# A change to a kernel

A Trainium2 kernel in raw Bass. Each change is traced through the code before it is run; then its result is given, and at the end why.

## The inputs

From the reference program:

~~~python
D_MODEL = 2048
BATCH = 1
SEQ = 256
DEPTH = 1
DEC_BATCH = 8
DEC_SEQ = 1
PAST_LEN = 2048
PAGE_SIZE = 128
EPS = 1e-6
MIX_WIDTH = D_MODEL
GLA_WIDTH = MIX_WIDTH // 2
GDN_WIDTH = MIX_WIDTH - GLA_WIDTH
GLA_HEADS = 4
GLA_DV = GLA_WIDTH // GLA_HEADS
GLA_DK = GLA_DV // 2
GLA_KW = GLA_HEADS * GLA_DK
GLA_GATE_RANK = 16
GLA_GATE_TEMP = 16.0
GDN_HEADS = 8
GDN_DV = GDN_WIDTH // GDN_HEADS
GDN_DK = GDN_DV
GDN_KW = GDN_HEADS * GDN_DK
GDN_VW = GDN_HEADS * GDN_DV
GDN_CONV_DIM = 2 * GDN_KW + GDN_VW
CONV_W = 4
CHUNK = 64
N_MEM = 256
XA_HEADS = 4
XA_HD = D_MODEL // XA_HEADS
D_FF = ((8 * D_MODEL + 767) // 768) * 256
IN_SIZES = (GLA_KW, GLA_KW, GLA_WIDTH, GLA_WIDTH, GLA_GATE_RANK, GDN_CONV_DIM, GDN_VW, GDN_HEADS, GDN_HEADS)
IN_COLS = sum(IN_SIZES)
kernel_name = "hybrid_gla_gdn_memory_decoder"
~~~

The reference program's inputs, by name, type and shape:

~~~text
x_prompt: float32 [1, 256, 2048]
x_sample: float32 [8, 1, 2048]
mem_prompt: float32 [1, 256, 2048]
cache_mem_k: float32 [1, 8, 256, 4, 512]
cache_mem_v: float32 [1, 8, 256, 4, 512]
state_gla: float32 [1, 8, 4, 128, 256]
state_gdn: float32 [1, 8, 8, 128, 128]
state_conv: float32 [1, 8, 3, 3072]
g_mix: float32 [1, 2048]
w_in: float32 [1, 2048, 7200]
gla_w_gate2: float32 [1, 16, 512]
gla_b_gate: float32 [1, 512]
gla_g_out: float32 [1, 256]
gdn_conv_w: float32 [1, 4, 3072]
gdn_a_log: float32 [1, 8]
gdn_dt_bias: float32 [1, 8]
gdn_g_out: float32 [1, 128]
w_out: float32 [1, 2048, 2048]
g_xattn: float32 [1, 2048]
g_mem: float32 [1, 2048]
xa_w_q: float32 [1, 2048, 2048]
xa_w_k: float32 [1, 2048, 2048]
xa_w_v: float32 [1, 2048, 2048]
xa_w_o: float32 [1, 2048, 2048]
g_ffn: float32 [1, 2048]
ffn_w_gate: float32 [1, 2048, 5632]
ffn_w_up: float32 [1, 2048, 5632]
ffn_w_down: float32 [1, 5632, 2048]
g_final: float32 [2048]
~~~

## The kernel

This version passes the check below. Parts that the changes do not touch are left out, as marked.

~~~python
from contextlib import ExitStack
import concourse.bass as bass
from concourse import mybir
F32 = mybir.dt.float32
R32 = mybir.dt.float32r
U32 = mybir.dt.uint32
ACT = mybir.ActivationFunctionType
ALU = mybir.AluOpType
AX_X = mybir.AxisListType.X
ds = bass.ds
P = 128
D = 2048
KT = D // P
T = 256
NB = 8
TT = T + NB
# ... lines 17 to 19 left out
HB = 8
RANK = 16
CT = 3 * HB
CW = 4
# ... lines 24 to 30 left out
XH, XD = 4, 512
NM = 256
# ... lines 33 to 35 left out
GAIN_MIX, GAIN_X, GAIN_MEM, GAIN_FFN, GAIN_FINAL, GAIN_GATE_B, GAIN_GLA, GAIN_GDN = 0, 16, 32, 48, 64, 80, 84, 86
LEVELS = 8
SQUARE_LEVELS = 5
# ... lines 39 to 45 left out
LO_CREDIT = 4
# ... lines 47 to 50 left out
ACC_CREDIT = 4
class Phase:
    def __init__(self, name, slots, k, s0, u0, t0):
        self.name, self.slots, self.k, self.s0, self.u0, self.t0 = name, slots, k, s0, u0, t0
        self.down = k == DK_
        self.wide = name in ("mem_k", "mem_v")
        self.loops = slots // 2
        self.narrow = self.down or name == "gu1"
        self.per = 2 if self.down else 4
        self.cols = TT
# ... lines 61 to 72 left out
def build(nc, a, o):
    PH = plan()
    LAST = PH["dn1"]
    with ExitStack() as ctx:
        def sem(name):
            return ctx.enter_context(nc.semaphore(name))
        base = (nc.sbuf_base + 31) // 32 * 32
        class Here:
            at = base
        def place(name, shape, dt, at=None):
            n = 4
            for d in shape[1:]:
                n *= d
            if at is None:
                at = Here.at
                Here.at += (n + 31) // 32 * 32
            return nc.alloc_sbuf_tensor_at(name, shape, dt, offset=at)
        cols = place("cols", [P, 87], F32)
        CONVW0 = Here.at
        convw = place("convw", [P, CW * CT], F32)
        ident = place("ident", [P, P], F32)
        ones = place("ones", [P, P], F32)
        tri = place("tri", [P, P], F32)
        LEVELS0 = Here.at
        levels = place("levels", [P, LEVELS, P], F32)
# ... lines 98 to 101 left out
        sq = place("sq", [P, 2, TT], F32)
        SSQ0 = Here.at
        ssq = place("ssq", [P, TT], F32)
# ... lines 105 to 108 left out
        C0 = Here.at
        w_hi = [place(f"w_hi{b}", [P, KT, P], R32) for b in range(2)]
        w_lo = [place(f"w_lo{b}", [P, KT, P], R32) for b in range(2)]
        A0 = Here.at
        act_hi = place("act_hi", [P, KT, TT], R32)
        act_lo = place("act_lo", [P, KT, TT], R32)
        M0 = Here.at
        cv = place("cv", [P, CT, TT], F32)
        gla = place("gla", [P, 32, TT], F32)
        S0 = Here.at
        strip = place("strip", [P, TT], F32)
        tail = place("tail", [P, 11, CT], F32)
        pre = place("pre", [P, 2, CW - 1 + TT], F32)
        G0 = Here.at
        cst = place("cst", [P, CT, 3 * NB], F32)
        cacc = place("cacc", [P, 2, TT], F32)
        B0 = Here.at
        xrows = place("xrows", [P, NC, D], F32, M0)
        xsrow = place("xsrow", [NB, D], F32, M0 + 16384)
        grows = place("grows", [87, P], F32, C0)
        cwrows = place("cwrows", [CW * CT, P], F32, C0 + 512)
        crows = place("crows", [3 * NB, CT * P], F32, C0 + 1024)
        UNIT = 16 * P * 4
        gE = [place(f"gE{b}", [P, GH, T], F32, C0 + 4096 * b) for b in range(2)]
        gst = place("gst", [P, NB, GH, GDV], F32, C0 + UNIT)
        A1 = C0 + UNIT + 32768
        gq = [place(f"gq{b}", [P, GH, T], F32, A1 + 8192 * b) for b in range(2)]
        gk = [place(f"gk{b}", [P, GH, T], F32, A1 + 8192 * b + 4096) for b in range(2)]
        gb = place("gb", [P, GH, T], F32, A1 + 16384)
        gsc = place("gsc", [P, GH * NC, P], F32, A1 + 20480)
# ... lines 139 to 146 left out
        tails = place("tails", [4 * CT, 3, P], F32, B0 + 10496)
# ... lines 148 to 218 left out
        yrows = place("yrows", [P, NC, D], F32, F0 + 24 * TT)
        ysrow = place("ysrow", [NB, D], F32, C0)
        piece = place("piece", [P, 1024], F32, F0 + 24 * TT + 8 * D)
        piece_row = place("piece_row", [P, 1024], F32, F0 + 24 * TT + 8 * D + 4096)
        new_rows = nc.dram_tensor("new_rows", [2 * NB, 1024], F32, kind="Internal").ap()
        ps = ctx.enter_context(nc.psum_tensor("ps", [P, 8, 512], F32))
        W4 = 4
        raw_landed = [sem(f"raw_landed{b}") for b in range(2)]
        hi_split = sem("hi_split")
        lo_split = sem("lo_split")
        units_done = sem("units_done")
        acc_free = sem("acc_free")
        rows_landed = sem("rows_landed")
        crows_landed = sem("crows_landed")
        xrows_landed = sem("xrows_landed")
        mrows_landed = sem("mrows_landed")
        consts_ready = sem("consts_ready")
        cols_turned = sem("cols_turned")
        cols_ready = sem("cols_ready")
        x_turned = sem("x_turned")
        x_ready = sem("x_ready")
        x_split = sem("x_split")
        pool_order = sem("pool_order")
        sq_ready = sem("sq_ready")
        ssq_zero = sem("ssq_zero")
        m_taken = sem("m_taken")
        x_taken = sem("x_taken")
# ... lines 246 to 268 left out
        ssq_ready = sem("ssq_ready")
        sum_ready = sem("sum_ready")
# ... lines 271 to 293 left out
        def pool_link(pool, ins):
            Count.pool += 1
            ins.then_inc(pool_order, 1)
            pool.wait_ge(pool_order, Count.pool)
# ... lines 298 to 311 left out
        def load(sp, ph, i, j):
            s = ph.s0 + 2 * i + j
            r = (ph.s0 + j) % 2
            sp.wait_ge(lo_split, 2 * s + 1)
            if ph.name == "strip":
                parts = [(raw[:, r, :, 0:32], kview(wi, 0, KT, COL_CODE, 32)),
                         (raw[:, r, :, 32:P], kview(wi, 0, KT, IN_COLS - 96, 96))]
            elif ph.name in ("gu0", "gu1"):
                c0 = (i * 2 + j) * P + (HALF_K * P if ph.name == "gu1" else 0)
                parts = [(raw[:, r, :, 0:P], kview(wg, 0, KT, c0, P)), (raw[:, r, :, P:2 * P], kview(wu, 0, KT, c0, P))]
            elif ph.wide:
                w = xk if ph.name == "mem_k" else xv
                parts = [(wide(raw[:, r, :, :])[:, 4 * m:4 * m + 4, :], kview(w, 8 * j + 4 * m, 4, i * 512, 512))
                         for m in range(2)]
            elif ph.down:
                k0 = (HALF_K if ph.name == "dn1" else 0) + j * DK_
                c0 = i * 256
                parts = [(raw[:, r, 0:6, :], kview(wd, k0, 6, c0, 256)),
                         (raw[:, r, 6:DK_, :], kview(wd, k0 + 6, DK_ - 6, c0, 256))]
            else:
                w = {"gdn": wi, "gla": wi, "r": wi, "z": wi, "w_out": wo, "x_q": xq, "x_o": xo}[ph.name]
                c0 = i * 512 + j * 256 + {"gdn": COL_GDN, "r": COL_R, "z": COL_Z}.get(ph.name, 0)
                parts = [(raw[:, r, 8 * m:8 * m + 8, :], kview(w, 8 * m, 8, c0, 256)) for m in range(2)]
            for dst, src in parts:
                sp.dma_start(dst, src).then_inc(raw_landed[r], 16)
        def load_part(sp, j, m):
# ... lines 338 to 340 left out
            if m:
                sp.wait_ge(lo_split, 2 * s + 1)
# ... lines 343 to 346 left out
        def split_hi(act, ph, i, u):
            r, landed, half, b, n = unit_of(ph, i, u)
# ... lines 349 to 352 left out
        def split_lo(dve, ph, i, u):
            r, landed, half, b, n = unit_of(ph, i, u)
# ... lines 355 to 357 left out
        def products(pe, ph, i, u, hi, lo, k0=0):
            b, n = (ph.u0 + u) % 2, ph.u0 + 4 * i + u
            t = ph.t0 + ph.per * i + (u % 2 if ph.down else u)
            first = not ph.down or u < 2
            last = not ph.down or u >= 2
            if first:
                pe.wait_ge(acc_free, t + (3 if ph.narrow else 1))
            pe.wait_ge(lo_split, n + 1 + LO_CREDIT)
            kk = k0 + (DK_ * (u // 2) if ph.down else 0)
            for k in range(ph.k):
                for m, (w, v) in enumerate(((w_lo, hi), (w_hi, lo), (w_hi, hi))):
                    mm = pe.matmul(ps[:, acc(ph, u), 0:ph.cols], w[b][:, k, :], v[:, kk + k, 0:ph.cols],
                                   start=first and k == 0 and m == 0,
                                   stop=last and k == ph.k - 1 and m == 2)
            mm.then_inc(units_done, 1)
        def half_split_hi(act, u, h):
            ph = PH["w_out"]
            r, landed, half, b, n = unit_of(ph, 0, u)
# ... lines 376 to 381 left out
        def half_split_lo(dve, u, h):
            ph = PH["w_out"]
            r, landed, half, b, n = unit_of(ph, 0, u)
# ... lines 385 to 442 left out
        def acc(ph, u):
            return (ph.t0 + (u % 2 if ph.down else u)) % 4
        def phase_pe(pe, ph, hi, lo):
            with pe.Fori(0, ph.loops) as i:
                for u in range(4):
                    products(pe, ph, i, u, hi, lo)
# ... lines 449 to 461 left out
        def tile_wait(eng, ph, i, u):
            eng.wait_ge(units_done, ph.u0 + 4 * i + u + 1 + UNIT_CREDIT)
        def out_of(ph, u):
            return ps[:, acc(ph, u), 0:ph.cols]
        def dve_take(dve):
            R = rstd[:, :]
            def residual(ph, i, u, base, gain):
                n = i * 2 + (u - 2) if ph.down else i * 4 + u
                tile_wait(dve, ph, i, u)
                dve.tensor_tensor(x[:, ds(n, 1), :], x[:, ds(n, 1), :], out_of(ph, u), ALU.add).then_inc(x_ready, 1)
                dve.wait_ge(x_ready, n + base + KT + 1)
                if gain is not None:
                    g = cols[:, ds(n + gain, 1)]
                    dve.tensor_scalar(act_hi[:, ds(n, 1), :], x[:, ds(n, 1), :], g, None, ALU.mult).then_inc(x_split, 1)
                    dve.wait_ge(x_split, n + base + 1)
                    dve.scalar_tensor_tensor(out=act_lo[:, ds(n, 1), :], in0=x[:, ds(n, 1), :], scalar=g,
                                             in1=act_hi[:, ds(n, 1), :], op0=ALU.mult, op1=ALU.subtract)\
                       .then_inc(acc_free, 1)
            def scaled(dst, r):
                def f(ph, i, u):
                    tile_wait(dve, ph, i, u)
                    dve.tensor_tensor(dst[:, ds(i * 4 + u, 1), 0:ph.cols], out_of(ph, u), r, ALU.mult)\
                       .then_inc(acc_free, 1)
                return f
            def gdn(ph, i, u):
# ... lines 487 to 490 left out
                dve.tensor_tensor(pre[:, b, 3:3 + TT], out_of(ph, u), R, ALU.mult).then_inc(acc_free, 1)
                dve.wait_ge(acc_free, ph.t0 + n + 1 + ACC_CREDIT)
                for j in range(CW):
                    w = convw[:, ds(n + j * CT, 1)]
                    for dst, src in ((cacc[:, b, 0:T], pre[:, b, j:j + T]),
# ... lines 496 to 499 left out
                        else:
                            ins = dve.scalar_tensor_tensor(out=dst, in0=src, scalar=w, in1=dst, op0=ALU.mult,
# ... lines 502 to 504 left out
            def gate_up(half):
                def f(ph, i, u):
# ... lines 507 to 510 left out
                    if u % 2 == 0:
                        dve.tensor_tensor(g_s[:, b, :], out_of(ph, u), R, ALU.mult).then_inc(acc_free, 1)
                        return
                    dve.tensor_tensor(u_s[:, b, :], out_of(ph, u), R, ALU.mult).then_inc(acc_free, 1)
                    dve.wait_ge(gate_act, c + 1)
                    dve.wait_ge(acc_free, ph.t0 + 4 * i + u + 1 + ACC_CREDIT)
                    dve.tensor_tensor(f_s[:, b, :], g_s[:, b, :], u_s[:, b, :], ALU.mult).then_inc(gate_in, 1)
                    dve.wait_ge(gate_in, 2 * c + 1)
                    dve.tensor_copy(ff_hi[:, ds(n, 1), :], f_s[:, b, :]).then_inc(gate_in, 1)
# ... lines 520 to 523 left out
            def down(last):
                def f(ph, i, u):
# ... lines 526 to 529 left out
                    ins = dve.tensor_tensor(x[:, ds(n, 1), :], x[:, ds(n, 1), :], out_of(ph, u), ALU.add)
                    ins.then_inc(acc_free, 1)
                return f
            return scaled, gdn, residual, gate_up, down
        G2 = [a["gla_w_gate2"][0], a["gla_b_gate"][0]]
# ... lines 535 to 538 left out
            return ps[:, b0 + n // 4, (n % 4) * P:(n % 4) * P + P]
        def heads_of(bank):
            return ps[:, bank, :].rearrange("p (u t) -> p u t", u=4)
        def halves(v, m):
            return v.rearrange("p h (n s m) -> p h n s m", s=2, m=m)
# ... lines 544 to 559 stand in the diff
            def stream(name):
                ph = PH[name]
                with sp.Fori(0, ph.loops) as i:
                    for j in range(2):
                        load(sp, ph, i, j)
            stream("gdn")
            stream("gla")
            sp.wait_ge(conv_done, CT + 2)
# ... lines 568 to 570 left out
            sp.wait_ge(units_done, PH["w_out"].u0 + UNIT_CREDIT)
            sp.dma_start(gst[:, :, :, :], a["state_gla"][0].rearrange("b h k v -> k b h v")).then_inc(N["sstate_landed"], 16)
            W(sp, "tails_copied", 3)
            sp.dma_start(o["conv_p"][0, 0].rearrange("j (t p) -> (j t) p", p=P), tails[0:3 * CT, 0, :]).then_inc(tails_out, 16)
            for b in range(NB):
                sp.dma_start(o["conv_s"][0][b, CW - 2].rearrange("(t p) -> t p", p=P),
                             tails[(b % 4) * CT:(b % 4 + 1) * CT, 1 + b // 4, :]).then_inc(tails_out, 16)
            W(sp, "gla_tok", 8)
            sp.dma_start(new_rows[0:NB, :], gvrow[:, :]).then_inc(new_rows_kept, 16)
            sp.wait_ge(lo_split, PH["w_out"].u0 + LO_CREDIT)
# ... lines 581 to 611 left out
            def piece_in(p):
# ... lines 613 to 615 left out
                elif p < EARLY_PIECES + RING:
                    sp.wait_ge(units_done, PH["mem_k"].u0 + UNIT_CREDIT)
# ... lines 618 to 621 left out
                dst, landed, _ = piece_at(p)
# ... lines 623 to 627 left out
                sp.dma_start(dst[:, :, :], part.rearrange("(m p) d -> p m d", p=P)).then_inc(landed, 16)
# ... lines 629 to 665 left out
        def _(pool):
            pool_link(pool, pool.memset(levels[:, :, :], 0.0))
            pool_link(pool, pool.memset(consts[:, 0:1], EPS))
            pool_link(pool, pool.memset(consts[:, 1:2], 1.0))
            pool_link(pool, pool.memset(ones[:, :], 1.0))
# ... lines 671 to 676 stand in the diff
                m = 1 << (l - 1)
                v = levels[:, l, :].rearrange("p (n s m) -> p n s m", s=2, m=m)[:, :, 1, :]
                nb = P // (2 * m)
                pool_link(pool, pool.memset(v, 1.0))
                pool_link(pool, pool.affine_select(out=v, in_=v, compare_op=ALU.is_ge, fill=0.0, base=0,
                                                   pattern=[[-2 * m, nb], [0, m]], channel_multiplier=1))
                pool_link(pool, pool.affine_select(out=v, in_=v, compare_op=ALU.is_ge, fill=0.0, base=m - 1,
                                                   pattern=[[2 * m, nb], [0, m]], channel_multiplier=-1))
            m = 1 << SQUARE_LEVELS
            nb = P // (2 * m)
            pool_link(pool, pool.memset(levels[:, 0, :], 0.0))
            v = levels[:, 0, :].rearrange("p (n s m) -> p n s m", s=2, m=m)[:, :, 0, :]
            pool_link(pool, pool.memset(v, 1.0))
            pool_link(pool, pool.affine_select(out=v, in_=v, compare_op=ALU.is_ge, fill=0.0, base=-m,
# ... lines 691 to 716 stand in the diff
                last = pool.memset(gk[b][:, :, :], 0.0)
            last.then_inc(N["prep"], 1)
            W(pool, "gla_dec", LEVELS + 1)
            pool.memset(gqe[:, :, :], 0.0).then_inc(columns_ready, 1)
            W(pool, "gdn_vb", 4)
            pool_link(pool, pool.memset(sqk, 0.0))
# ... lines 723 to 728 left out
            pool.tensor_tensor(nsq[:, 0:8:2, :], nsq[:, 0:8:2, :], nsq[:, 1:8:2, :], ALU.add).then_inc(N["gdn_qkm"], 1)
# ... lines 730 to 741 left out
            with pool.Fori(0, KT // 2) as i:
                for b in range(2):
                    n = i * 2 + b
                    W(pool, "m_turned", n + 1)
                    pool.tensor_copy(mt[b], mrows[:, :, ds(i * 2 * P + b * P, P)]).then_inc(mt_ready, 1)
            pool_link(pool, pool.memset(window, 0.0))
            pool.memset(window[:, NB * XH - 1:NB * XH], 1.0).then_inc(columns_ready, 1)
            squares(3, taken(PH["x_o"]), x, TT)
            squares(4, taken(PH["dn1"]), x, TT)
        @block.tensor
        def _(pe):
            def turn(dst, src):
                return pe.transpose(dst, src, ident[0:src.shape[0], 0:src.shape[0]])
            def sum_squares(k, width):
# ... lines 756 to 780 stand in the diff
                    products(pe, ph, i, u, act_hi, act_lo)
                    W(pe, "gdn_sq", i * 4 + u + 1)
                    W(pe, "gdn_ln", i * 4 + u + 1)
                    pe.matmul(ps[:, 4 + u % 2, 0:TT], ones[:, :], sq[:, u % 2, :], start=True, stop=True)\
                      .then_inc(N["gdn_sum"], 1)
            phase_pe(pe, PH["r"], act_hi, act_lo)
            phase_pe(pe, PH["z"], act_hi, act_lo)
            pe.wait_ge(acc_free, PH["w_out"].t0 + ACC_CREDIT)
            for c in range(NC):
                turn(ps[:, 0, c * P:(c + 1) * P], strip[:, c * P:(c + 1) * P])
            turn(ps[0:NB, 0, 2 * P:3 * P], strip[:, T:TT])
            pe.wait_ge(conv_done, CT + 2)
            for g, (j0, nj) in enumerate(((0, 3), (3, 4), (7, 4))):
                mm = turn(ps[0:nj * CT, 1, g * P:(g + 1) * P], tail[:, j0:j0 + nj, :].rearrange("p j t -> p (j t)"))
            mm.then_inc(N["turned"], 1)
            pe.wait_ge(scalars_landed, 16 * 3)
            for h in range(GH):
                mm = pe.matmul(ps[:, 4 + h, 0:TT], w2[:, h * P:(h + 1) * P], strip[0:RANK, :], start=True, stop=True)
            mm.then_inc(N["gla_pre"], 1)
            W(pe, "gdn_g", 1)
            for c in range(NC):
                pe.matmul(ps[:, 2, c * HB:(c + 1) * HB], tri[:, :], sm(G_)[:, :, c], start=True, stop=True)
                mm = pe.matmul(ps[:, 2, (2 + c) * HB:(3 + c) * HB], ones[:, :], sm(G_)[:, :, c], start=True, stop=True)
            mm.then_inc(N["gdn_gcol"], 1)
            W(pe, "gla_la", 1)
            W(pe, "gdn_scal", 1)
            for n in range(NC * 8):
                c, t = n // 8, n % 8
                mm = turn(unit_ps(4, n), gla[:, 8 + t, c * P:(c + 1) * P])
            mm.then_inc(N["gla_turned"], 1)
            for l in range(LEVELS):
# ... lines 812 to 872 left out
            def norm_sum(t):
# ... lines 874 to 876 left out
                pe.matmul(ps[:, 5, 0:TT], ones[:, :], nsq[:, 2 * t, :], start=True, stop=True).then_inc(N["norm_sum"], 1)
# ... lines 878 to 1177 left out
        def _(act):
            def split(ph, i, u):
                split_hi(act, ph, i, u)
            def rms(k, width, n):
                act.wait_ge(sum_ready, k)
                act_link(act, act.activation(rstd[:, 0:width], ps[:, 7, 0:width], ACT.Ln, scale=1.0 / n,
                                             bias=consts[:, 0:1]))
                act.activation(rstd[:, 0:width], rstd[:, 0:width], ACT.Exp, scale=-0.5).then_inc(rstd_ready, 1)
            def none(ph, i, u):
                pass
            def gdn_take(ph, i, u):
# ... lines 1189 to 1191 left out
                act.activation(cv[:, ds(n, 1), :], cacc[:, u % 2, :], ACT.Silu).then_inc(conv_done, 1)
            def length_squares(i, u):
                W(act, "gdn_sum", i * 4 + u + 1)
                act.activation(sq[:, u % 2, :], cv[:, ds(i * 4 + u, 1), :], ACT.Square).then_inc(N["gdn_sq"], 1)
# ... lines 1196 to 1199 left out
            def output_gate(t0):
                def f(ph, i, u):
                    act.wait_ge(acc_free, ph.t0 + 4 * i + u + 1 + ACC_CREDIT)
# ... lines 1203 to 1205 left out
            def gate_take(ph, i, u):
                if u % 2 == 0:
                    act.wait_ge(acc_free, ph.t0 + 4 * i + u + 1 + ACC_CREDIT)
# ... lines 1209 to 1234 left out
            def run_with_pieces(half, take, nxt):
# ... lines 1236 to 1254 left out
                for u in range(4):
                    split(ph, i, u + 2) if u < 2 else split(PH[nxt], 0, u - 2)
                    take(ph, i, u)
            def run(name, take, nxt, before=None):
                ph = PH[name]
                with act.Fori(0, ph.loops - 1) as i:
                    for u in range(4):
                        if before is not None:
                            before(i, u)
                        split(ph, i, u + 2) if u < 2 else split(ph, i + 1, u - 2)
                        take(ph, i, u)
                i = ph.loops - 1
                for u in range(4):
                    if before is not None:
                        before(i, u)
                    if u < 2:
                        split(ph, i, u + 2)
# ... lines 1272 to 1280 stand in the diff
            rms(1, TT, D)
            run("gdn", gdn_take, "gla")
            run("gla", length_log, "r", length_squares)
            W(act, "gdn_ln", KT + 2)
            act.activation(rlen[:, :, :], rlen[:, :, :], ACT.Exp, scale=-0.5).then_inc(N["gdn_ln"], 1)
# ... lines 1286 to 1294 left out
            for g, rows in enumerate((3 * CT, 4 * CT, 4 * CT)):
                act.activation(tails[0:rows, g, :], ps[0:rows, 1, g * P:(g + 1) * P], ACT.Copy).then_inc(N["tails_copied"], 1)
# ... lines 1297 to 1306 left out
            for l in range(1, LEVELS):
                if l == 4:
                    W(act, "silu_g", 16)
                    for e in range(2):
                        v = gla[:, 16 + e:24:2, :]
                        act.activation(v, v, ACT.Copy, scale=cols[:, GAIN_GLA + e:GAIN_GLA + e + 1]).then_inc(N["silu_g"], 1)
                    v = gla[:, 24:32, :]
                    act.activation(v, v, ACT.Copy, scale=cols[:, GAIN_GDN:GAIN_GDN + 1]).then_inc(N["silu_g"], 1)
# ... lines 1315 to 1328 left out
            for m in range(2):
                act.activation(gkdt[:, 4 * m:4 * m + 4, :], heads_of(m), ACT.Copy).then_inc(N["gla_tok"], 1)
            for m in range(2):
                act.activation(gvrow[:, m * 512:(m + 1) * 512], ps[0:NB, 2 + m, :], ACT.Copy).then_inc(N["gla_tok"], 1)
# ... lines 1333 to 1338 left out
            for g in range(4):
                W(act, "gdn_turned", g + 1)
                act.activation(ktok[:, 4 * g:4 * g + 4, :], heads_of(2 * (g % 2)), ACT.Copy).then_inc(N["gdn_ktok"], 1)
            W(act, "gla_smm", NB)
            act.activation(grow[:, :], ps[0:GH * NB, 5, 0:GDV], ACT.Copy).then_inc(rows_copied, 1)
# ... lines 1344 to 1349 left out
            def sum_taken(t):
                W(act, "norm_sum", t + 1)
                act.activation(nsq[:, 2 * t + 1, :], ps[:, 5, 0:TT], ACT.Copy).then_inc(N["norm_rb"], 1)
# ... lines 1353 to 1368 left out
            act.activation(srow[:, :], ps[0:32, 1, :], ACT.Copy).then_inc(rows_copied, 1)
            for n in range(4 * (LEVELS - 2)):
# ... lines 1371 to 1373 left out
                act.activation(Y[:, 4 * g:4 * g + 4, :], heads_of(bank), ACT.Copy).then_inc(N["y_copied"], 1)
                if n == 3:
                    W(act, "gdn_sbc", 1)
                    act.activation(sbc[:, :], ps[:, 1, 0:320], ACT.Copy).then_inc(sx_copied, 1)
            W(act, "norm_rb", GH + 2)
            act.wait_ge(N["state_out"], 16)
            def gated_hi(m):
                act.wait_ge(gla_gated, 2 * m + 2)
                act.activation(oa_hi[:, 4 * m:4 * m + 4, :], gla[:, 16 + 4 * m:20 + 4 * m, :], ACT.Copy).then_inc(o_hi, 1)
            for g in range(2):
                W(act, "gdn_f", g + 1)
                act.activation(nw[:, 4 * g:4 * g + 4, :], heads_of(g), ACT.Copy, scale=-1.0)
                act.activation(uu[:, 8 * g:8 * g + 8:2, :], heads_of(2 + g), ACT.Copy).then_inc(N["gdn_e"], 1)
# ... lines 1387 to 1442 left out
            def keep_rows(g, v):
# ... lines 1444 to 1446 left out
                act.wait_ge(units_done, ph.u0 + 4 * g + 4 + UNIT_CREDIT)
                for c in range(2):
                    act.activation(vm[:, c, g * XD:(g + 1) * XD], ps[:, (ph.t0 + 2 * g + c) % 4, :], ACT.Copy,
                                   scale=small[:, MRSTD, c:c + 1]).then_inc(acc_free, 1)
            def keep_columns(g):
# ... lines 1452 to 1454 left out
                for m in range(2):
                    act.activation(flat(kT[:, 4 * g + 2 * m:4 * g + 2 * m + 2, :]), ps[:, 4 + m, :], ACT.Copy).then_inc(k_kept, 1)
# ... lines 1457 to 1463 left out
            def first_values(n):
                dst, landed, count = piece_at(NB * XH + n)
                act.wait_ge(landed, count)
                act.activation(dst[:, 0, :], dst[:, 0, :], ACT.Copy, scale=pT_s[:, 0, n:n + 1]).then_inc(v_first, 1)
            for n in range(3 * KT):
# ... lines 1469 to 1473 left out
                if n in (4, 10, 18, 26):
# ... lines 1475 to 1478 left out
                    act.activation(q_rows[0:2 * NB, h % 2, :], ps[0:2 * NB, 6, :], ACT.Copy).then_inc(q_kept, 1)
# ... lines 1480 to 1485 left out
                if n in (23, 27, 31, 35):
                    h = (n - 23) // 4
                    W(act, "att_pturned", h + 1)
                    act.activation(prT[:, h, 0:2 * T], ps[:, 5, :], ACT.Copy).then_inc(N["att_pT"], 1)
# ... lines 1490 to 1501 left out
            act.activation(orow[:, :], ps[0:NB * XH, 6, :], ACT.Copy).then_inc(rows_copied, 1)
# ... lines 1503 to 1515 left out
        def _(dve):
            scaled, gdn, residual, gate_up, down = dve_take(dve)
            def link(ins):
                dve_link(dve, ins)
            def split(ph, i, u):
                split_lo(dve, ph, i, u)
# ... lines 1522 to 1534 left out
            def halves_of(k, src, gain, hi, lo, done):
                w = src.shape[-1]
                g = cols[:, gain + k:gain + k + 1]
                link(dve.tensor_scalar(hi[:, k, 0:w], src, g, None, ALU.mult))
                dve.scalar_tensor_tensor(out=lo[:, k, 0:w], in0=src, scalar=g, in1=hi[:, k, 0:w], op0=ALU.mult,
                                         op1=ALU.subtract).then_inc(done, 1)
            dve.memset(strip[:, 0:1], 0.0).then_inc(units_done, UNIT_CREDIT)
            dve.memset(strip[:, 1:2], 0.0).then_inc(lo_split, LO_CREDIT)
            dve.memset(strip[:, 2:3], 0.0).then_inc(acc_free, ACC_CREDIT)
            dve.memset(strip[:, 3:4], 0.0).then_inc(conv_done, 2)
            dve.memset(strip[:, 4:5], 0.0).then_inc(m_taken, 2)
            dve.memset(strip[:, 12:13], 0.0).then_inc(N["gdn_sum"], 2)
            dve.memset(strip[:, 13:14], 0.0).then_inc(N["gdn_ln"], 2)
            dve.memset(strip[:, 7:8], 0.0).then_inc(N["m_turned"], 2)
            dve.memset(strip[:, 9:10], 0.0).then_inc(k_kept, 2)
# ... lines 1550 to 1569 stand in the diff
            tile_wait(dve, PH["strip"], 0, 0)
            dve.tensor_tensor(strip[:, :], ps[:, 0, 0:TT], rstd[:, :], ALU.mult).then_inc(acc_free, 1)
            run("gdn", gdn, "gla")
            run("gla", scaled(gla, rstd[:, :]), "r")
            run("r", scaled(gla[:, 16:24, :], rstd[:, :]), "z")
# ... lines 1575 to 1619 left out
            for h in range(GH):
                for c in range(NC):
                    tok = slice(c * P, (c + 1) * P)
                    ins = dve.tensor_tensor_scan(gb[:, h, tok], ones[:, :], gz[:, h, tok], 0.0, ALU.mult, ALU.add)
# ... lines 1624 to 1629 left out
            def differences(l):
                m = 1 << (l - 1)
                nb = T // (2 * m)
                v = gb[:, :, :].rearrange("p h (n s m) -> p (h n) s m", s=2, m=m)
                e = gE[l % 2][:, :, :].rearrange("p h (n s m) -> p (h n) s m", s=2, m=m)
                if l >= 3:
                    W(dve, "gla_lvl", l - 2)
                mid = v[:, :, 0, m - 1:m].broadcast_to([P, GH * nb, m])
                dve.tensor_tensor(e[:, :, 1, :], v[:, :, 1, :], mid, ALU.subtract)
                dve.tensor_tensor(e[:, :, 0, :], mid, v[:, :, 0, :], ALU.subtract).then_inc(N["gla_dec"], 1)
            def pick(l):
                W(dve, "gla_scored", l + 1)
                if l:
                    W(dve, "gla_picked", l)
                for m in range(2):
                    v = gsc[:, 4 * m:4 * m + 4, :]
                    mask = b3(levels[:, l, :], 4)
                    if l == 0:
                        ins = dve.tensor_tensor(v, heads_of(m), b3(ident[:, :], 4), ALU.mult)
# ... lines 1649 to 1652 left out
            for l in range(1, LEVELS):
                if l + 1 < LEVELS:
# ... lines 1655 to 1689 left out
            for h in range(GH):
                ins = dve.scalar_tensor_tensor(out=gsf[:, h, :], in0=gs1[:, h, :], scalar=gel[:, h, :],
# ... lines 1692 to 1704 left out
            def masks(g):
# ... lines 1706 to 1710 left out
                for n in range(4):
# ... lines 1712 to 1716 left out
                    ins = dve.scalar_tensor_tensor(out=qk[:, n, :], in0=ps[:, b0 + 3, at_n], scalar=beta, in1=qk[:, n, :],
# ... lines 1718 to 1769 left out
            def sample_outputs():
# ... lines 1771 to 1775 left out
                rows = [v[:, :, :].rearrange("p b h -> p (b h)") for v in (su, so, skq2)]
# ... lines 1777 to 1857 left out
            def query_and_memory(ph, i, u):
                n = i * 4 + u
                W(dve, "m_turned", n + 1 + 2)
                src = ps[:, W4 + u % 2, 0:NM]
# ... lines 1862 to 1875 left out
            def sample_scores(n):
                h, b = n // NB, n % NB
                src, landed, count = piece_at(n)
# ... lines 1879 to 1931 left out
            for j in range(KT):
# ... lines 1933 to 1935 left out
                src = ps[:, 4 + j % 2, 0:T]
# ... lines 1937 to 1941 left out
            src = ps[:, 7, 0:KT * NB].rearrange("p (d h b) -> p h d b", d=4, h=XH)
            link(dve.tensor_copy(by_head(ow_hi[:, :, T:TT]), src))
            dve.tensor_tensor(by_head(ow_lo[:, :, T:TT]), src, by_head(ow_hi[:, :, T:TT]), ALU.subtract).then_inc(N["s_oe"], 1)
            def new_state(half, i):
# ... lines 1946 to 1948 left out
                for h in range(heads):
                    k = gks[:, h, ds(i, 1)] if half == 0 else gdk[:, 1, ds(i * HB + h, 1)]
                    v = piece[:, h * n:(h + 1) * n]
                    ins = dve.scalar_tensor_tensor(out=v, in0=piece_row[:, h * n:(h + 1) * n], scalar=k, in1=v,
# ... lines 1953 to 1981 left out
            for g in range(4):
                for t in range(4):
                    k = 4 * g + t
                    ins = dve.scalar_tensor_tensor(out=yT[:, k, :], in0=x[:, k, :],
# ... lines 1986 to 1998 left out
def kernel(**inputs):
# ... lines 2000 to 2004 left out
    arrays, ins, outs = {}, {}, {}
    for name in _INS:
        v = _np.ascontiguousarray(inputs[name])
        arrays[f"in_{name}_dram"] = v
        ins[name] = nc.dram_tensor(f"in_{name}_dram", v.shape, _mybir.dt.from_np(v.dtype), kind="ExternalInput").ap()
# ... lines 2010 to 2014 left out
~~~

## The check

Each version is built for the chip and then run in the instruction-level simulator with its race detector on. The run must end, and the outputs must be finite and agree with the reference within bounds. A version can fail by a data race, a semaphore race, a deadlock, NaN or inf, wrong values, a read of memory that it has not written, or a refusal by the build. The simulator fills memory that was never written with NaN and refuses most reads of bytes that still belong to an earlier tile.

## Change 1, to the kernel above

~~~diff
--- before.py
+++ after.py
@@ -544,16 +544,12 @@
         block = ctx.enter_context(nc.Block())
         @block.sync
         def _(sp):
-            for name, r0, n in (("g_mix", GAIN_MIX, 16), ("g_xattn", GAIN_X, 16), ("g_mem", GAIN_MEM, 16),
-                                ("g_ffn", GAIN_FFN, 16), ("g_final", GAIN_FINAL, 16),
-                                ("gla_b_gate", GAIN_GATE_B, 4), ("gla_g_out", GAIN_GLA, 2), ("gdn_g_out", GAIN_GDN, 1)):
-                src = a[name] if name == "g_final" else a[name][0]
-                sp.dma_start(grows[r0:r0 + n, :], src.rearrange("(r p) -> r p", p=P)).then_inc(rows_landed, 16)
-            sp.dma_start(cwrows[:, :], a["gdn_conv_w"][0].rearrange("j (t p) -> (j t) p", p=P)).then_inc(rows_landed, 16)
+            rows = a["x_prompt"][0].rearrange("(c p) d -> p c d", p=P)
+            for m in range(2):
+                sp.dma_start(xrows[:, :, m * (D // 2):(m + 1) * (D // 2)], rows[:, :, m * (D // 2):(m + 1) * (D // 2)])\
+                  .then_inc(xrows_landed, 16)
+            load(sp, PH["strip"], 0, 0)
             sp.dma_start(crows[:, :], a["state_conv"][0].rearrange("b j c -> (b j) c")).then_inc(crows_landed, 16)
-            sp.dma_start(xrows[:, :, :], a["x_prompt"][0].rearrange("(c p) d -> p c d", p=P)).then_inc(xrows_landed, 16)
-            sp.dma_start(xsrow[:, :], a["x_sample"].rearrange("b s d -> (b s) d")).then_inc(xrows_landed, 16)
-            load(sp, PH["strip"], 0, 0)
             sp.dma_start(dtb[:, :], a["gdn_dt_bias"][0].partition_broadcast(P)).then_inc(scalars_landed, 16)
             sp.dma_start(alog[:, :], a["gdn_a_log"][0].partition_broadcast(P)).then_inc(scalars_landed, 16)
             sp.dma_start(o["conv_s"][0][:, 0:CW - 2, :], a["state_conv"][0][:, 1:CW - 1, :]).then_inc(outs, 16)
@@ -671,6 +667,26 @@
             pool_link(pool, pool.affine_select(out=levels[:, 0, :], in_=levels[:, 0, :], compare_op=ALU.not_equal,
                                                fill=1.0, base=0, pattern=[[-1, P]], channel_multiplier=1))
             pool_link(pool, pool.tensor_copy(ident[:, :], levels[:, 0, :]))
+            pool.memset(pre[:, :, 0:CW - 1], 0.0).then_inc(consts_ready, 1)
+            def squares(k, waits, src, width):
+                base = KT * (k - 1)
+                waits(0)
+                if k > 1:
+                    pool.wait_ge(sum_ready, k - 1)
+                pool.memset(ssq[:, 0:width], 0.0).then_inc(ssq_zero, 1)
+                pool.wait_ge(ssq_zero, k)
+                with pool.Fori(0, KT // 2) as i:
+                    for b in range(2):
+                        n = i * 2 + b
+                        waits(n)
+                        pool.tensor_tensor(sq[:, b, 0:width], src[:, ds(n, 1), 0:width], src[:, ds(n, 1), 0:width],
+                                           ALU.mult).then_inc(sq_ready, 1)
+                        pool.wait_ge(sq_ready, n + base + 1)
+                        pool.tensor_tensor(ssq[:, 0:width], ssq[:, 0:width], sq[:, b, 0:width], ALU.add)\
+                            .then_inc(ssq_ready, 1)
+            def taken(ph):
+                return lambda n: pool.wait_ge(acc_free, n + ph.t0 + 1 + ACC_CREDIT)
+            squares(1, lambda n: pool.wait_ge(x_ready, n + 1), x, TT)
             pool_link(pool, pool.affine_select(out=tri[:, :], in_=ones[:, :], compare_op=ALU.is_ge, fill=0.0, base=0,
                                                pattern=[[1, P]], channel_multiplier=-1))
             for l in range(1, LEVELS):
@@ -691,26 +707,8 @@
                                                pattern=[[-2 * m, nb], [0, m]], channel_multiplier=1))
             pool_link(pool, pool.affine_select(out=v, in_=v, compare_op=ALU.is_ge, fill=0.0, base=2 * m - 1,
                                                pattern=[[2 * m, nb], [0, m]], channel_multiplier=-1))
-            pool.memset(pre[:, :, 0:CW - 1], 0.0).then_inc(consts_ready, 1)
-            def squares(k, waits, src, width):
-                base = KT * (k - 1)
-                waits(0)
-                if k > 1:
-                    pool.wait_ge(sum_ready, k - 1)
-                pool.memset(ssq[:, 0:width], 0.0).then_inc(ssq_zero, 1)
-                pool.wait_ge(ssq_zero, k)
-                with pool.Fori(0, KT // 2) as i:
-                    for b in range(2):
-                        n = i * 2 + b
-                        waits(n)
-                        pool.tensor_tensor(sq[:, b, 0:width], src[:, ds(n, 1), 0:width], src[:, ds(n, 1), 0:width],
-                                           ALU.mult).then_inc(sq_ready, 1)
-                        pool.wait_ge(sq_ready, n + base + 1)
-                        pool.tensor_tensor(ssq[:, 0:width], ssq[:, 0:width], sq[:, b, 0:width], ALU.add)\
-                            .then_inc(ssq_ready, 1)
-            def taken(ph):
-                return lambda n: pool.wait_ge(acc_free, n + ph.t0 + 1 + ACC_CREDIT)
-            squares(1, lambda n: pool.wait_ge(x_ready, n + 1), x, TT)
+            pool_link(pool, pool.memset(sq[:, 0, 0:1], 0.0))
+            pool.memset(sq[:, 0, 0:1], 0.0).then_inc(consts_ready, 1)
             pool.wait_ge(acc_free, PH["w_out"].t0 + ACC_CREDIT)
             for b in range(2):
                 pool.memset(gq[b][:, :, :], 0.0)
@@ -756,25 +754,49 @@
                 pe.wait_ge(ssq_ready, KT * k)
                 pe.matmul(ps[:, 7, 0:width], ones[:, :], ssq[:, 0:width], start=True, stop=True).then_inc(sum_ready, 1)
             pe.wait_ge(consts_ready, 1)
-            pe.wait_ge(rows_landed, 16 * 9)
-            turn(ps[:, 4, 0:87], grows[:, :])
-            turn(ps[:, 4, P:P + CW * CT], cwrows[:, :])
-            pe.wait_ge(crows_landed, 16)
-            for t in range(CT):
-                mm = turn(ps[:, 5 + t // 12, (t % 12) * 24:(t % 12) * 24 + 24], crows[:, t * P:(t + 1) * P])
-            mm.then_inc(cols_turned, 1)
-            pe.wait_ge(xrows_landed, 32)
-            pe.wait_ge(cols_ready, 3)
-            for k in range(KT):
+            pe.wait_ge(rows_landed, 16 * 10)
+            turn(ps[:, 1, 0:87], grows[:, :])
+            turn(ps[:, 1, P:P + CW * CT], cwrows[:, :]).then_inc(cols_turned, 1)
+            def turn_rows(k):
+                if k % 8 == 0:
+                    pe.wait_ge(xrows_landed, 16 * (k // 8 + 1))
                 if k >= 4:
-                    pe.wait_ge(x_taken, k - 3)
+                    pe.wait_ge(x_ready, k - 3)
                 for c in range(NC):
                     turn(ps[:, W4 + k % 4, c * P:(c + 1) * P], xrows[:, c, k * P:(k + 1) * P])
                 turn(ps[:, W4 + k % 4, T:TT], xsrow[:, k * P:(k + 1) * P]).then_inc(x_turned, 1)
-            pe.wait_ge(x_taken, KT)
-            products(pe, PH["strip"], 0, 0, act_hi, act_lo)
+            ph = PH["strip"]
+            def strip_products(k):
+                if k == 0:
+                    pe.wait_ge(acc_free, ph.t0 + 1)
+                    pe.wait_ge(lo_split, ph.u0 + 1 + LO_CREDIT)
+                pe.wait_ge(x_taken, k + 1)
+                for m, (w, v) in enumerate(((w_lo, act_hi), (w_hi, act_lo), (w_hi, act_hi))):
+                    mm = pe.matmul(ps[:, acc(ph, 0), 0:TT], w[ph.u0 % 2][:, k, :], v[:, k, :],
+                                   start=k == 0 and m == 0, stop=k == KT - 1 and m == 2)
+                if k == KT - 1:
+                    mm.then_inc(units_done, 1)
+            for k in range(14):
+                turn_rows(k)
+            for k in range(9):
+                strip_products(k)
+            turn_rows(14)
+            turn_rows(15)
+            for k in range(9, KT):
+                strip_products(k)
+            pe.wait_ge(crows_landed, 16)
+            for t in range(CT):
+                mm = turn(ps[:, 2 + t // 12, (t % 12) * 24:(t % 12) * 24 + 24], crows[:, t * P:(t + 1) * P])
+            mm.then_inc(cols_turned, 1)
+            ph = PH["gdn"]
+            products(pe, ph, 0, 0, act_hi, act_lo)
             sum_squares(1, TT)
-            phase_pe(pe, PH["gdn"], act_hi, act_lo)
+            pe.wait_ge(cols_ready, 4)
+            for u in range(1, 4):
+                products(pe, ph, 0, u, act_hi, act_lo)
+            with pe.Fori(1, ph.loops) as i:
+                for u in range(4):
+                    products(pe, ph, i, u, act_hi, act_lo)
             ph = PH["gla"]
             with pe.Fori(0, ph.loops) as i:
                 for u in range(4):
@@ -1272,9 +1294,19 @@
                     elif nxt is not None:
                         split(PH[nxt], 0, u - 2)
                     take(ph, i, u)
+            for name, r0, n in (("g_mix", GAIN_MIX, 16), ("g_xattn", GAIN_X, 16), ("g_mem", GAIN_MEM, 16),
+                                ("g_ffn", GAIN_FFN, 16), ("g_final", GAIN_FINAL, 16),
+                                ("gla_b_gate", GAIN_GATE_B, 4), ("gla_g_out", GAIN_GLA, 2), ("gdn_g_out", GAIN_GDN, 1)):
+                src = a[name] if name == "g_final" else a[name][0]
+                act.dma_start(grows[r0:r0 + n, :], src.rearrange("(r p) -> r p", p=P)).then_inc(rows_landed, 16)
+            act.dma_start(cwrows[:, :], a["gdn_conv_w"][0].rearrange("j (t p) -> (j t) p", p=P)).then_inc(rows_landed, 16)
+            act.dma_start(xsrow[:, :], a["x_sample"].rearrange("b s d -> (b s) d")).then_inc(rows_landed, 16)
             act.wait_ge(dve_credit, 1)
-            act.wait_ge(cols_turned, 1)
-            split(PH["strip"], 0, 0)
+            for k in range(KT):
+                if k == KT // 2:
+                    split(PH["strip"], 0, 0)
+                act.wait_ge(x_taken, k + 1)
+                act.activation(x[:, k, :], ps[:, W4 + k % 4, 0:TT], ACT.Copy).then_inc(x_ready, 1)
             split(PH["gdn"], 0, 0)
             act.wait_ge(consts_ready, 1)
             split(PH["gdn"], 0, 1)
@@ -1550,20 +1582,19 @@
             dve.memset(strip[:, 5:6], 0.0).then_inc(N["s_dot"], 2)
             dve.memset(small[:, :, :], 0.0).then_inc(dve_credit, 1)
             dve.wait_ge(cols_turned, 1)
-            dve.tensor_copy(cols[:, :], ps[:, 4, 0:87]).then_inc(cols_ready, 1)
-            dve.tensor_copy(convw[:, :], ps[:, 4, P:P + CW * CT]).then_inc(cols_ready, 1)
+            dve.tensor_copy(cols[:, :], ps[:, 1, 0:87]).then_inc(cols_ready, 1)
+            dve.tensor_copy(convw[:, :], ps[:, 1, P:P + CW * CT]).then_inc(cols_ready, 1)
+            dve.wait_ge(cols_ready, 2)
+            for k in range(KT):
+                if k == 10:
+                    split(PH["strip"], 0, 0)
+                dve.wait_ge(x_turned, k + 1)
+                halves_of(k, ps[:, W4 + k % 4, 0:TT], GAIN_MIX, act_hi, act_lo, x_taken)
+            split(PH["gdn"], 0, 0)
+            dve.wait_ge(cols_turned, 2)
             for m in range(2):
-                ins = dve.tensor_copy(cst[:, 12 * m:12 * m + 12, :].rearrange("p t (j b) -> p t b j", j=3),
-                                      ps[:, 5 + m, 0:288].rearrange("p (t b j) -> p t b j", t=12, j=3))
-            ins.then_inc(cols_ready, 1)
-            dve.wait_ge(cols_ready, 3)
-            for k in range(KT):
-                dve.wait_ge(x_turned, k + 1)
-                src = ps[:, W4 + k % 4, 0:TT]
-                dve.tensor_copy(x[:, k, :], src).then_inc(x_ready, 1)
-                halves_of(k, src, GAIN_MIX, act_hi, act_lo, x_taken)
-            split(PH["strip"], 0, 0)
-            split(PH["gdn"], 0, 0)
+                dve.tensor_copy(cst[:, 12 * m:12 * m + 12, :].rearrange("p t (j b) -> p t b j", j=3),
+                                ps[:, 2 + m, 0:288].rearrange("p (t b j) -> p t b j", t=12, j=3)).then_inc(cols_ready, 1)
             split(PH["gdn"], 0, 1)
             dve.wait_ge(rstd_ready, 1)
             dve.wait_ge(consts_ready, 1)
~~~

### Trace

1. Hunks in order.
 a. Sync queue: the small-row, `cwrows` and `xsrow` DMAs leave. `x_prompt` becomes two column halves (`xrows_landed` 16, 32). The strip load now comes before the `crows` DMA.
 b. Pool: the `consts_ready` increment on the `pre` memset and `squares(1, ...)` move before `tri` and the levels.
 c. Pool: two memsets of `sq[:, 0, 0:1]` follow the levels; the second increments `consts_ready` again.
 d. PE: gains go to bank 1, `crows` turns to banks 2 and 3 and after the strip products. Turns and strip products interleave. `gdn` trip 0 is peeled, with `cols_ready` 4.
 e. ACT: issues ten row DMAs, drops `act.wait_ge(cols_turned, 1)`, splits the strip at k=8, and copies PSUM to `x` (`x_ready`).
 f. DVE: the `x` copy goes, the strip split moves to k=10, the `cst` copies move after the first `gdn` split and read banks 2 and 3.

2. Row loads. Eight gain DMAs, `cwrows` and `xsrow` give ten increments of 16 on `rows_landed`, and PE waits `16 * 10`. `xsrow` is covered by this count. `turn_rows(0)` waits `xrows_landed` 16 and k=8 waits 32. Could 16 be met by a mix of the two half loads? The Trainium skill says that two DMAs in flight on one semaphore can fill each other's counts, so 16 does not prove that the first half landed. The second half's early increments can make up the 16 while part of the first is still in flight. This is a real weakness at k=0..7: another candidate for a race, on `xrows[:, :, 0:1024]`.

3. The x pipeline on banks 4..7. For k=0, PE turns into bank 4 and increments `x_turned` to 1. DVE waits 1, writes `act_hi` and `act_lo`, and increments `x_taken`. ACT waits `x_taken` 1, reads bank 4 and increments `x_ready`. At k=4 PE waits `x_ready` 1 before reusing bank 4; at k=13 it waits 10; at k=15 it waits 12. DVE and ACT never hold one bank together, because ACT waits for DVE's last read. Closed.

4. Could the interleave hang? ACT reaches its strip split after eight copies, which need `x_taken` 8. DVE gets there without any split. DVE stops at k=10 for the split, whose high part ACT starts once it has finished k=7. PE has issued turns 0..13 by then, the last needing `x_ready` 10; ACT can copy k=8 and k=9 after its split, as DVE has taken 0..9. Strip products 0..8 need `lo_split` and `x_taken` up to 9. Turns 14 and 15 need `x_ready` 11 and 12, which follow. No cycle appears in the printed waits.

5. Banks 1 to 3. The strip accumulates in bank 0, as DVE reads `ps[:, 0, 0:TT]` for it. `cols` and `convw` are read from bank 1 before any `x_taken`, so the first `gdn` product finds bank 1 drained. Products u=1..3 come after `pe.wait_ge(cols_ready, 4)`, which counts two bank 1 copies and two `cst` copies. Closed.

6. The weights against the rows in the same bytes. `C0 = Here.at` stands directly before `w_hi`. Each `w_hi[b]` is `[P, KT, P]`, that is 16 * 128 * 4 = 8192 bytes per partition: `w_hi[0]` is C0..C0+8192 and `w_hi[1]` is C0+8192..C0+16384. The line `crows = place("crows", [3 * NB, CT * P], F32, C0 + 1024)` gives 24 * 128 * 4 = 12288 bytes, C0+1024..C0+13312 on partitions 0..23. So `crows` overlaps both: 7168 bytes of `w_hi[0]` and 5120 of `w_hi[1]`. Whatever parity `ph.u0` has, the strip's weights overlap `crows`.

7. Is there still an order between them? The earlier code had PE turn all of `crows`, then `mm.then_inc(cols_turned, 1)`, and ACT waited `act.wait_ge(cols_turned, 1)` before `split(PH["strip"], 0, 0)`. That wait is removed. ACT now splits at k=8, having waited only for `dve_credit` and `x_taken` 8. `x_taken` 8 implies that `grows` and `cwrows` were turned (DVE waits `cols_turned` 1 and `cols_ready` 2), so those two are safe. It says nothing of `crows`, whose semaphore `crows_landed` is waited only by PE, after strip product 15.

8. Does the body of `split_hi`, which is left out, matter? Not for the finding: `strip_products` prints its reads, `w[ph.u0 % 2][:, k, :]` with `w_hi`, for all 16 k. The `crows` DMA writes those bytes on partitions 0..23, and PE waits `crows_landed` only afterwards. The DMA is issued after the strip load on the sync queue, and the Trainium skill says that DMAs on one queue are not ordered in completion, so `raw_landed` proves nothing about `crows`. The DMA write and PE's read are therefore unordered.

9. The other direction follows. PE later reads `crows[:, t * P:(t + 1) * P]` for t=0..23, and t=0 starts at C0+1024, t=14 at C0+8192. Those bytes must hold weights for the strip to be multiplied, and convolution rows for the turn. No printed instruction reloads `crows` between. If the DMA is late, the strip weights are overwritten; if early, `cst` receives weights. ACT's `split(PH["gdn"], 0, 0)` prepares the other buffer, also with no wait on `cols_turned` 2. So both halves of `crows` are exposed.

10. The new pool memsets. After `squares(1, ...)`, PE can go on through `sum_ready` to ACT, whose later `gla` run writes `sq[:, u % 2, :]` by `ACT.Square`. The memset of `sq[:, 0, 0:1]` signals `consts_ready` 2, while the printed ACT and DVE waits on it are for 1. No printed wait puts that memset before the Square: a second unordered pair. `tri` and the levels lose the same guard; whether a left-out wait on `prep` covers their readers cannot be told.

11. Ranking. The `crows` overlap is met first among the certain faults, in the opening lines of the kernel, and exists for either parity of the strip's buffer. On any timing one of the two users sees the other's bytes, but with the race detector on, the unordered DMA and PE or ACT accesses are expected to be reported before wrong values reach an output. The `sq` memset and the shared `xrows_landed` count come behind it. The forecast is a data race on the `w_hi`/`crows` bytes.

Verdict before the run: it fails with a data race (chance of passing: 3 in 100).

### Result

The version failed with a semaphore race.

~~~text
SemaphoreRace: PE (I-1184) waits for semaphore $108 xrows_landed >= 16, which can be met by SP (I-172) (incremented it to 16) and also by SP (I-173) (incremented it to 32): on hardware the wait may pass after either.
~~~

## Trying a fix

Step 2 found this: PE's 16 at `turn_rows(0)` is `xrows_landed`, which SP I-172 raises to 16 and I-173 to 32. Each half needs its own semaphore. The patch also moves `crows` (steps 6 to 9) and restores the guards of step 10.

~~~diff
--- before.py
+++ after.py
@@ -128,5 +128,5 @@
         grows = place("grows", [87, P], F32, C0)
         cwrows = place("cwrows", [CW * CT, P], F32, C0 + 512)
-        crows = place("crows", [3 * NB, CT * P], F32, C0 + 1024)
+        crows = place("crows", [3 * NB, CT * P], F32, M0 + CT * TT * 4)
         UNIT = 16 * P * 4
         gE = [place(f"gE{b}", [P, GH, T], F32, C0 + 4096 * b) for b in range(2)]
@@ -231,5 +231,5 @@
         rows_landed = sem("rows_landed")
         crows_landed = sem("crows_landed")
-        xrows_landed = sem("xrows_landed")
+        xrows_landed = [sem(f"xrows_landed{b}") for b in range(2)]
         mrows_landed = sem("mrows_landed")
         consts_ready = sem("consts_ready")
@@ -548,5 +548,5 @@
             for m in range(2):
                 sp.dma_start(xrows[:, :, m * (D // 2):(m + 1) * (D // 2)], rows[:, :, m * (D // 2):(m + 1) * (D // 2)])\
-                  .then_inc(xrows_landed, 16)
+                  .then_inc(xrows_landed[m], 16)
             load(sp, PH["strip"], 0, 0)
             sp.dma_start(crows[:, :], a["state_conv"][0].rearrange("b j c -> (b j) c")).then_inc(crows_landed, 16)
@@ -760,5 +760,5 @@
             def turn_rows(k):
                 if k % 8 == 0:
-                    pe.wait_ge(xrows_landed, 16 * (k // 8 + 1))
+                    pe.wait_ge(xrows_landed[k // 8], 16)
                 if k >= 4:
                     pe.wait_ge(x_ready, k - 3)
@@ -820,4 +820,5 @@
                 mm = pe.matmul(ps[:, 4 + h, 0:TT], w2[:, h * P:(h + 1) * P], strip[0:RANK, :], start=True, stop=True)
             mm.then_inc(N["gla_pre"], 1)
+            pe.wait_ge(consts_ready, 2)
             W(pe, "gdn_g", 1)
             for c in range(NC):
@@ -1313,4 +1314,5 @@
             rms(1, TT, D)
             run("gdn", gdn_take, "gla")
+            act.wait_ge(consts_ready, 2)
             run("gla", length_log, "r", length_squares)
             W(act, "gdn_ln", KT + 2)
~~~

Each half now has one increment to 16 on its own semaphore. `crows` takes 12288 of the 33792 bytes of `gla`, past `cv`, `xrows` and `xsrow`, and is turned before `gla` is filled; no space is added. The waits for `consts_ready` 2 follow `squares(1)` without a cycle. Left over are one more semaphore, a left-out early user of those bytes, and unordered counts or reads in left-out lines. Chance of passing: 77 in 100.

The patched version passed the check.

The run confirms the patched version in the simulator; it was not run on a chip. Separate semaphores cure the reported race and keep both half loads. The `crows` move and the two waits for `consts_ready` 2 were not tested alone. Those waits order ACT's `gla` run and PE's `tri` products after the pool's masks. That no left-out early user touches the new `crows` bytes is not printed.

## Why change 1 failed

The rule that decides the case is on the Trainium skill's DMA page: two DMAs in flight that share a semaphore can fill each other's counts, so each slot in flight needs its own. Before the change, PE waited for 32 before its first turn of `xrows`. That was the full total of the one `x_prompt` load and the `xsrow` load, so no partial count was ever trusted. After the change SP issues both halves with no wait between them, each adds 16 to the one semaphore, and PE waits for only 16 at k=0. Nothing orders the second half's increments after that wait or after the first half's increments.

On a chip the turns could read stale rows: the page reports stale data read this way on trn2. For this kernel that is not run.

The trace in hindsight. Step 2 found the weakness but called it "another candidate for a race" on `xrows` and did not class it as a semaphore race. Step 11 then put it behind the `crows` overlap without comparing program order. In the printed PE code `turn_rows(0)` comes before any strip product, and ACT's strip split needs `x_taken` 8, hence eight turns. The ambiguous wait is met first on every schedule.

Step 4 is also wrong in "PE has issued turns 0..13 by then" for the start of ACT's split: `x_ready` can be at most 8 there, which admits turns up to 11. Its finding of no cycle is unaffected.

The `crows` overlap of steps 6 to 9 is sound by the printed code (7168 and 5120 bytes recount), though no run reported it. Step 11 is too strong in "On any timing one of the two users sees the other's bytes": if the `crows` DMA lands after strip product 15 has read its weights, and ACT splits the first `gdn` weights only after the `crows` turns, neither user sees wrong bytes. The patched version lacks the overlap, as `crows` starts at `M0 + CT * TT * 4`, where `gla` starts. It keeps the `sq` memsets of step 10, and ACT's wait for `consts_ready` 2 orders them before the Squares. No run reported that pair either.

To carry over. When several DMAs increment one semaphore, check each wait below the full total. It is a semaphore race unless the increments that it does not count are ordered after the wait, or after the increments that it counts. Wait for the full total, add such an order, or give each DMA its own semaphore. Rank it against other faults by where its wait stands in program order.
